# A change to a kernel

A Trainium2 kernel in raw Bass. Each change is traced through the code before it is run; then its result is given, and at the end why.

## The inputs

From the reference program:

~~~python
D_MODEL = 1024
BATCH = 1
SEQ = 256
DEPTH = 1
CHUNK = 64
RWKV_HEAD_DIM = 64
RWKV_WIDTH = D_MODEL
RWKV_HEADS = RWKV_WIDTH // RWKV_HEAD_DIM
CONV_WIDTH = D_MODEL
CONV_KERNEL = 31
DECAY_LORA = D_MODEL // 16
A_LORA = D_MODEL // 16
V_LORA = D_MODEL // 32
G_LORA = D_MODEL // 8
D_FF = -(-8 * D_MODEL // (3 * 256)) * 256
N_IN_COLS = 3 * RWKV_WIDTH + 2 * CONV_WIDTH + 2 * D_MODEL
RMS_EPS = 1e-6
LN_EPS = 1e-5
GN_EPS = 64e-5
DEPTH_2 = 2
N_MIXERS = 2
N_SSD = (DEPTH_2 + 1) // 2
N_FOX = DEPTH_2 // 2
EPS = 1e-6
SSD_EXPAND = 2
SSD_D_INNER = SSD_EXPAND * D_MODEL
SSD_HEAD_DIM = 64
SSD_HEADS = SSD_D_INNER // SSD_HEAD_DIM
SSD_GROUPS = 4
SSD_HPG = SSD_HEADS // SSD_GROUPS
SSD_STATE = 128
SSD_CONV = 4
SSD_CHUNK = 128
SSD_CONV_DIM = SSD_D_INNER + 2 * SSD_GROUPS * SSD_STATE
SSD_IN_DIM = SSD_D_INNER + SSD_CONV_DIM + SSD_HEADS
FOX_HEAD_DIM = 64
FOX_HEADS = D_MODEL // FOX_HEAD_DIM
FOX_D = FOX_HEADS * FOX_HEAD_DIM
FOX_IN_DIM = 4 * FOX_D + FOX_HEADS
def setup_inputs(seed=0):
    out = dict(first_inputs(seed))
    for name, value in second_inputs(seed + 1).items():
        if name != "x":
            out[name + "_2"] = value
    return out
def setup_inputs(seed=0):
    import zlib
    import numpy as np
    out = dict(_drawn_inputs(seed))
    spreads = {}
    factors = {'decay_w1': 4.08,
     'decay_w2': 4.126,
     'k_k': 2.744,
     'gn_b': 8.0,
     'conv_b': 4.208,
     'conv_ln_b': 8.0,
     'mix_norm_g_2': 6.533,
     'ffn_norm_g_2': 8.0,
     'ssd_conv_b_2': 7.052,
     'ssd_d_2': 145.309,
     'ssd_norm_g_2': 8.0,
     'fox_b_f_2': 12.407,
     'fox_q_norm_g_2': 88.845,
     'fox_k_norm_g_2': 34.262,
     'ffn_conv_b_2': 8.0,
     'final_norm_g_2': 22.673}
    for name, (base, spread) in spreads.items():
        noise = np.random.default_rng([zlib.crc32(name.encode()), seed]).standard_normal(out[name].shape)
        drawn = base * np.exp(spread * noise) if base else spread * noise
        out[name] = __import__('jax').numpy.asarray(drawn.astype(out[name].dtype))
    for name, factor in factors.items():
        out[name] = (out[name] * factor).astype(out[name].dtype)
    return out
~~~

## The kernel

This version passes the check below. Parts that the changes do not touch are left out, as marked.

~~~python
from contextlib import ExitStack
import concourse.bass as bass
from concourse import mybir
F32 = mybir.dt.float32
F32R = mybir.dt.float32r
ALU = mybir.AluOpType
ACT = mybir.ActivationFunctionType
AX_X = mybir.AxisListType.X
P = 128
T = 256
D = 1024
KC = D // P
FF = 2816
FC = FF // P
UNIT_COLS = 512
M_PER_UNIT = UNIT_COLS // P
LOOKAHEAD = 3
EXP_MINUS_HALF = 0.6065306597126334
RMS_EPS, LN_EPS, GN_EPS = 1e-6, 1e-5, 64e-5
# ... lines 20 to 22 left out
CONV_TAPS = 31
SSD_INNER, SSD_HEADS, SSD_GROUPS, SSD_TAPS = 2048, 32, 4, 4
SSD_Z, SSD_XBC = SSD_INNER // P, (SSD_INNER + 2 * SSD_GROUPS * P) // P
FOX_HEADS = 16
# ... lines 27 to 34 stand in the diff
        g = u % self.k_split
        return sum(self.nkc[:g])
def params_of(a):
    out = []
# ... lines 39 to 45 stand in the diff
        n = flat.shape[0] // P
        out.append((name, n, flat.rearrange("(n p) -> n p", p=P)))
    return out
def build(nc, a, out):
    ctx = ExitStack()
    with ctx:
        sems = {}
        def sem(name):
            if name not in sems:
                sems[name] = ctx.enter_context(nc.semaphore(name))
            return sems[name]
        def sb(name, shape, dt=F32):
            return ctx.enter_context(nc.sbuf_tensor(name, shape, dt))
        raw = [sb(f"raw{i}", [P, KC, UNIT_COLS]) for i in range(2)]
        w_hi = [sb(f"w_hi{i}", [P, KC, P], F32R) for i in range(M_PER_UNIT)]
        w_lo = [sb(f"w_lo{i}", [P, KC, P], F32R) for i in range(M_PER_UNIT)]
        x_res = sb("x_res", [P, KC, T])
        x_hi_base = nc.sbuf_base
        x_hi = sb("x_hi", [P, KC, T], F32R)
        x_lo = sb("x_lo", [P, KC, T], F32R)
        sub_base = nc.sbuf_base
        sub = sb("sub", [P, 12, T])
        arena_base = nc.sbuf_base
        pj = sb("pj", [P, 96, T])
# ... lines 70 to 78 left out
        rstd = sb("rstd", [P, T])
# ... lines 80 to 139 left out
        act_hi = nc.alloc_sbuf_tensor_at("act_hi", [P, FC, T], F32R, offset=arena_base)
        act_lo = nc.alloc_sbuf_tensor_at("act_lo", [P, FC, T], F32R, offset=arena_base + FC * T * 4)
# ... lines 142 to 171 left out
        key_bias = [pj[:, 40:48, :].rearrange("p a b -> p (a b)").rearrange("p (h k) -> p h k", k=P),
                    pj[:, 80:96, :]]
        v_tok = pj[:, 48:56, :].rearrange("p a b -> p (a b)").rearrange("p (c f) -> p c f", c=2)
        NS, FOX_UNITS, O_GROUP = 4, 16, 4
        sc = [pj[:, 56 + 2 * i:58 + 2 * i, :] for i in range(NS)]
        pt = [pj[:, 64 + 2 * i:66 + 2 * i, :].rearrange("p a b -> p (a b)") for i in range(NS)]
        fox_stat = pj[:, 72, :].rearrange("p (s h) -> p s h", h=2 * FOX_UNITS)
        fox_w = pj[:, 73, 0:KC * FOX_HEADS].rearrange("p (k n) -> p k n", n=FOX_HEADS)
        def fox_unit(i):
            q, r = divmod(i, O_GROUP)
# ... lines 182 to 188 stand in the diff
            v = uv[c % 2][CHUNK:2 * CHUNK, :].rearrange("p (m r h v) -> p r m h v", m=2, r=4, h=2)
            return v[:, r].rearrange("p m h v -> p m (h v)")
        def u_out(r):
            return pb[4][quarter[r], 0:T].rearrange("p (m n) -> p m n", m=2)
        acs_dram = nc.dram_tensor("acs_dram", [3, SSD_HEADS, P], F32, kind="Internal").ap()
        sub_in = nc.dram_tensor("sub_in", [CHUNK, P, CHUNK], F32, kind="Internal").ap()
        cum_dram = nc.dram_tensor("cum_dram", [FOX_HEADS, T], F32, kind="Internal").ap()
        HALF = UNIT_COLS // 2
        halves = (slice(0, HALF), slice(HALF, UNIT_COLS))
        def cols(ap, first):
            v = ap.rearrange("(k p) n -> p k n", p=P)
            return lambda u: [(c, v[:, :, bass.ds(first + UNIT_COLS * u + c.start, HALF)]) for c in halves]
        def gate_up(g, up):
            parts = [w.rearrange("(k p) n -> p k n", p=P) for w in (g, up)]
            return lambda u: [(c, v[:, :, bass.ds(HALF * u, HALF)]) for c, v in zip(halves, parts)]
        def k_split(ap, nkc, parts):
            v = ap.rearrange("(k p) n -> p k n", p=P)
            def source(u):
# ... lines 207 to 212 stand in the diff
        up2, down2 = a["ffn_w_up_2"], a["ffn_w_down_2"]
        L = {}
        order = []
        def layer(name, sources, nkc, **kw):
            L[name] = Layer(name, sources, nkc, **kw)
            order.append(L[name])
        def lora_in(u):
            return [(slice(0, 64), a["decay_w1"][0].rearrange("(k p) n -> p k n", p=P)),
# ... lines 221 to 231 left out
        layer("down0", k_split(a["ffn_w_down"][0], down_kc, 3), down_kc * 2, k_split=3)
        layer("ssd_z", cols(a["ssd_w_in_2"][0], 0), [KC] * 4)
        layer("ssd_xbc", cols(a["ssd_w_in_2"][0], SSD_INNER), [KC] * 6)
        layer("ssd_out", k_split(a["ssd_w_out_2"][0], [8, 8], 2), [8, 8] * 2, k_split=2)
        layer("up1", gate_up(up2[0][:, 0:FF], up2[0][:, FF:2 * FF]), [KC] * 11)
        layer("down1", k_split(down2[0], down_kc, 3), down_kc * 2, k_split=3)
        layer("fox_qk", cols(a["fox_w_in_2"][0], 0), [KC] * 4)
        layer("fox_v", cols(a["fox_w_in_2"][0], 2 * D), [KC] * 2)
# ... lines 240 to 246 stand in the diff
        for ly in order:
            ly.u0, ly.item0, ly.evac0 = unit, item, evac
            ly.landed, ly.free = ([], []), ([], [])
            for u in range(len(ly)):
                s = unit % 2
                for half in range(2):
                    landed[s][half] += 16 * ly.dmas[half]
                    ly.landed[half].append(landed[s][half])
                    ly.free[half].append(occupant[s][half])
                    occupant[s][half] = ("w_lo_ready", item + M_PER_UNIT // 2 * (half + 1))
                unit += 1
                item += M_PER_UNIT
                if u % ly.k_split == ly.k_split - 1:
                    evac += M_PER_UNIT
            ly.item1, ly.evac1 = item, evac
        def units(eng, ly, body, lead=0):
            n = len(ly)
            pairs = (n - lead - 2) // 2 if n >= 6 and ly.k_split == 1 else 0
# ... lines 265 to 274 left out
        BANKS = M_PER_UNIT
# ... lines 276 to 280 left out
        def pe_layer(pe, ly, hi, lo, in_ready, in_base, hook=None, after_two=None, halfway=None, high_first=False):
            def body(u, p, last):
                part = u % ly.k_split if isinstance(u, int) else 0
                k0, nk = (ly.first_k(u), ly.nkc[u]) if isinstance(u, int) else (0, KC)
# ... lines 285 to 287 left out
                if halfway and isinstance(u, int) and u == 0:
# ... lines 289 to 291 left out
                    for k in range(nk):
# ... lines 293 to 295 left out
                        for m in range(done):
                            if k == 0:
                                pe.wait_ge(sem("w_lo_ready"), ly.item0 + m + 1)
# ... lines 299 to 301 left out
                            mm = pe.matmul(o, w_lo[m][:, k, :], hi[:, k, :], start=False, stop=k == nk - 1)
                            if k == nk - 1:
                                mm.then_inc(sem("block_done"), 1)
                if high_first and isinstance(u, int) and u == 0:
                    done = LOOKAHEAD
                    for m in range(done):
                        pe.wait_ge(sem("evac_done"), ly.evac0 + m + 1)
                        pe.wait_ge(sem("w_lo_ready"), ly.item0 + m + 1)
# ... lines 310 to 314 left out
                    for m in range(done):
                        for k in range(nk):
                            if m == 0:
                                pe.wait_ge(sem(in_ready), in_base + k + 1)
                            mm = pe.matmul(pb[m][:, 0:T], w_hi[m][:, k, :], lo[:, k, :], start=False, stop=k == nk - 1)
                        mm.then_inc(sem("block_done"), 1)
                    after_two()
                for m in range(done, M_PER_UNIT):
                    pe.wait_ge(sem("w_lo_ready"), ly.item0 + M_PER_UNIT * u + m + 1)
                    if first:
                        pe.wait_ge(sem("evac_done"), ly.evac0 + M_PER_UNIT * group + m + 1)
                    for k in range(nk):
                        if isinstance(u, int) and u < ly.k_split and m == 0:
                            pe.wait_ge(sem(in_ready), in_base + k0 + k + 1)
                        o = pb[m][:, 0:T]
                        pe.matmul(o, w_hi[m][:, k, :], hi[:, k0 + k, :], start=first and k == 0, stop=False)
                        pe.matmul(o, w_hi[m][:, k, :], lo[:, k0 + k, :], start=False, stop=False)
                        mm = pe.matmul(o, w_lo[m][:, k, :], hi[:, k0 + k, :], start=False, stop=final and k == nk - 1)
                    mm.then_inc(sem("block_done"), 1)
                    if after_two and not done and isinstance(u, int) and (u, m) == (0, 1):
                        after_two()
# ... lines 336 to 341 stand in the diff
            if m % (M_PER_UNIT // 2) == 0:
                half = m // (M_PER_UNIT // 2)
                act.wait_ge(sem(f"landed{s}{half}"), nth(ly, u, p, ly.landed[half]))
# ... lines 345 to 356 stand in the diff
                split(eng, ly, 0, 0, m)
        def split_next(split, eng, ly, nxt, u, p, m, last):
            if m + LOOKAHEAD < M_PER_UNIT:
                split(eng, ly, u, p, m + LOOKAHEAD)
            elif not last:
                split(eng, ly, u + 1, (p + 1) % 2, m + LOOKAHEAD - M_PER_UNIT)
            elif nxt:
                split(eng, nxt, 0, 0, m + LOOKAHEAD - M_PER_UNIT)
        def act_layer(act, ly, hook=None, lead=0, nxt=None, begin=None):
# ... lines 366 to 373 left out
        def dve_layer(dve, ly, out_block, hook=None, rest_last=False, nxt=None, begin=None, lead=0):
            def body(u, p, last):
                for m in range(M_PER_UNIT):
                    at_first = begin and isinstance(u, int) and u + m == 0
                    if not rest_last or at_first:
                        split_next(dve_rest, dve, ly, nxt, u, p, m, last)
                    if at_first:
                        begin()
                    if not isinstance(u, int) or u % ly.k_split == ly.k_split - 1:
                        dve.wait_ge(sem("block_done"), ly.item0 + M_PER_UNIT * u + m + 1 + BANKS)
                        out_block(u // ly.k_split if isinstance(u, int) else u, m)
                    if rest_last and not at_first:
                        split_next(dve_rest, dve, ly, nxt, u, p, m, last)
                    if hook:
                        hook(u, m)
            units(dve, ly, body, 2 if begin else lead)
        def par_col(name, i):
            c = col[name]
            return par[:, c + i:c + i + 1] if isinstance(i, int) else par[:, bass.ds(c + i, 1)]
        def tile(base, i):
            return pj[:, base + i, :]
        class Chain:
            def __init__(self, eng, name):
                self.eng, self.sem, self.n = eng, sem(name), 0
# ... lines 398 to 402 left out
            def link(self, ins):
                self.go(ins)
                self.sync()
        X_BASE = {0: 0, 1: 4 * KC, 2: 5 * KC, 3: 6 * KC, 4: 7 * KC, "fox": 8 * KC, 5: 9 * KC}
        RSTD_NORM, RSTD_BRANCH = (1, 3, 5, 6, 7, 8, 9), (2, 4)
# ... lines 408 to 416 left out
        def load_params(eng, tiles, signal, share=slice(None)):
            for t, p0, m, src in list(param_pieces(tiles))[share]:
                eng.dma_start(par_tok[p0:p0 + m, t, :], src).then_inc(sem(signal), 16)
# ... lines 420 to 426 left out
        def _(sp):
            sp.dma_start(x_tok, a["x"][0].rearrange("(c p) d -> p c d", p=P)).then_inc(sem("x_loaded"), 16)
            load_params(sp, range(1), "par_first", slice(0, PAR_SHARE))
            for ly in order:
                s0 = ly.u0 % 2
                def body(u, p, last):
# ... lines 433 to 439 stand in the diff
                            sp.wait_ge(sem("w_lo_ready"), ly.item0 + M_PER_UNIT * (u - 2) + M_PER_UNIT // 2 * (half + 1))
# ... lines 441 to 453 stand in the diff
                    sp.dma_start(heads_col[0:FOX_HEADS, 2:3], a["fox_b_f_2"][0].rearrange("(h a) -> h a", a=1)).then_inc(sem("small_loaded"), 16)
                    for h in range(2):
                        for i, name in enumerate(("fox_q_norm_g_2", "fox_k_norm_g_2")):
                            sp.dma_start(fox_g[64 * h:64 * h + 64, i:i + 1], a[name][0].rearrange("(d a) -> d a", a=1)).then_inc(sem("small_loaded"), 16)
                        sp.dma_start(d_rows[64 * h:64 * h + 64, :], a["ssd_d_2"][0].rearrange("(a h) -> a h", a=1).broadcast_to([64, SSD_HEADS])).then_inc(sem("small_loaded"), 16)
                if ly is order[0]:
                    for u in range(len(ly)):
                        if u == 2:
                            load_params(sp, range(1, par_tiles), "par_loaded")
                        body(u, u % 2, False)
                    for i, (n, rows) in enumerate((("decay_w2", slice(0, 64)), ("a_2", slice(64, 128)), ("g_2", slice(0, 128)))):
# ... lines 465 to 474 stand in the diff
            go, sync, link = ch.go, ch.sync, ch.link
            link(pool.memset(ident[:, :], 0.0))
            link(pool.affine_select(out=ident[:, :], in_=ident[:, :], compare_op=ALU.not_equal, fill=1.0, base=0,
# ... lines 478 to 502 left out
            def add_squares(n):
                def add(i, j):
                    link(pool.tensor_tensor(sub[:, i:i + 2, :], sub[:, i:i + 2, :], sub[:, j:j + 2, :], ALU.add))
                for i in (0, 4):
                    pool.wait_ge(sem("sq_ready"), KC * n + i + 4)
# ... lines 508 to 534 left out
            def decay_piece(i):
                c, hq = divmod(i, 8)
                src = acs_dram[c].rearrange("(a h) l -> a (h l)", a=1)[:, 4 * P * hq:4 * P * hq + 4 * P]
# ... lines 538 to 548 left out
            for h in range(2):
                src = acs_dram[2].rearrange("(a m t) l -> t a m l", a=1, t=2)[h]
# ... lines 551 to 568 left out
            silu_tiles(L["up2"], 2)
        @block.scalar
        def _(act):
# ... lines 572 to 574 left out
            def log_exp():
                act.preload_act_table_set("natural_log_exp_and_others")
# ... lines 577 to 581 left out
                    act.wait_ge(sem("x_ready"), KC * n + k + 1)
                    act.activation(x_hi[:, k, :], x_res[:, k, :], ACT.Copy, scale=par_col(name, o + k)).then_inc(sem("x_hi_ready"), 1)
                    if n and k:
                        act.activation(sub[:, k - 1, :], x_res[:, k - 1, :], ACT.Square).then_inc(sem("sq_ready"), 1)
# ... lines 586 to 588 left out
                    act.activation(sub[:, k, :], x_res[:, k, :], ACT.Square).then_inc(sem("sq_ready"), 1)
# ... lines 590 to 593 left out
                act.activation(rstd[:, :], rs[:, :], ACT.Exp, scale=-0.5).then_inc(sem("rstd_ready"), 1)
            def norm_root(n, bank=7):
                act.wait_ge(sem("ssq_done"), n + 1)
                inverse_root(bank)
# ... lines 598 to 600 left out
            def mix_keep(i, tiles):
                for k in tiles:
                    first = L["rk"].evac0 + KC * i if i < 2 else L["v"].evac0
                    act.wait_ge(sem("evac_done"), first + k + 1 + BANKS)
                    act.activation(slot((R, K, V)[i])[:, k, :], unmixed[i][:, k, :], ACT.Copy,
                                   scale=keep[:, KC * i + k:KC * i + k + 1]).then_inc(sem("mix_kept"), 1)
# ... lines 607 to 626 left out
            def lora_evac(f, dst, bias):
                for j in range(4):
# ... lines 629 to 631 left out
                    if bias:
                        go(act.activation(slot(dst)[:, 2 * j, :], bank[:, 0:T], ACT.Sigmoid, bias=par_col(bias, 2 * j)))
                        act.activation(slot(dst)[:, 2 * j + 1, :], bank[:, T:2 * T], ACT.Sigmoid,
                                       bias=par_col(bias, 2 * j + 1)).then_inc(sem("lora_ready"), 1)
# ... lines 636 to 640 left out
            def v_stages(u, m):
# ... lines 642 to 652 left out
                if i == 3:
                    sync()
                    act.wait_ge(sem("lora_ready"), 8)
                    for k in range(KC):
                        act.activation(rate_tmp[:, k, :], slot(A)[:, k, :], ACT.Identity, scale=par_col("k_a", k),
                                       bias=keep[:, 3 * KC + k:3 * KC + k + 1]).then_inc(sem("mix_kept"), 1)
# ... lines 659 to 763 left out
            def y_heads(u, m):
                if (u, m) == (0, 1):
                    act.wait_ge(sem("pool_stages"), GN_ROOTED)
                    for k in range(KC):
                        act.activation(slot(R)[:, k, :], slot(R)[:, k, :], ACT.Identity, scale=par_col("gn_w", k),
                                       bias=par_col("gn_b", k)).then_inc(sem("gn_root"), 1)
# ... lines 770 to 782 left out
            def branch_squares(i, first, tiles):
                for k in tiles:
                    act.wait_ge(sem("evac_done"), first + k + 1 + BANKS)
                    act.activation(sub[:, k, :], tile(64 if i else 0, k), ACT.Square).then_inc(sem("osq_ready"), 1)
# ... lines 787 to 798 left out
            def ffn(n, up, down, nxt=None, down_hook=None):
                src = g_tile if n == 0 else c_tile
                def sig(u, m):
                    if n == 0:
                        act.wait_ge(sem("evac_done"), up.evac0 + M_PER_UNIT * u + m + 1 + BANKS)
                    else:
                        act.wait_ge(sem("glu_gate"), FC * (n - 1) + 2 * u + m + 1)
                    act.activation(s_tile[m], src[m], ACT.Silu).then_inc(sem("glu_silu_raw"), 1)
                def head(u, m):
                    act.wait_ge(sem("evac_done"), up.evac0 + M_PER_UNIT * u + m + 3 + BANKS)
                    j = 2 * u + m
                    o = act_hi[:, j, :] if isinstance(u, int) else act_hi[:, bass.ds(j, 1), :].rearrange("p a b -> p (a b)")
                    act.activation(o, a_tile[m], ACT.Copy).then_inc(sem("act_hi_ready"), 1)
                def hook(u, m):
                    if m == 1:
                        sig(u, 0)
                        sig(u, 1)
# ... lines 816 to 823 stand in the diff
                    branch_squares(1, first, [m])
                if u == len(L["down0"]) - 1 and m >= 2:
                    branch_squares(1, first, [M_PER_UNIT + m - 2])
            ffn(0, L["up0"], L["down0"], L["ssd_z"], down0_hook)
            post_norm(1, L["down0"].evac0, 7)
            norm_in(2)
            def z_sigmoids(u):
                act.wait_ge(sem("evac_done"), L["ssd_z"].evac0 + M_PER_UNIT * (u + 1) + BANKS)
# ... lines 832 to 838 left out
            def xbc_hook(u, m):
# ... lines 840 to 842 left out
                act.wait_ge(sem("evac_done"), L["ssd_xbc"].evac0 + j + 1 + BANKS)
                act.activation(tile_of(j), conv_in[m], ACT.Identity, scale=par_col("ssd_conv_w_2", (SSD_TAPS - 1) * SSD_XBC + j),
                               bias=par_col("ssd_conv_b_2", j)).then_inc(sem("xbc_begun"), 1)
# ... lines 846 to 849 left out
            def step_sizes():
                log_exp()
                act.wait_ge(sem("small_loaded"), 16 * 12)
# ... lines 853 to 855 left out
                act.activation(dt_e, dt_e, ACT.Ln, bias=1.0).then_inc(sem("log_ready"), 1)
# ... lines 857 to 953 left out
            def gate_sigmoid(g):
                act.wait_ge(sem("evac_done"), L["fox_g"].evac0 + BANKS + O_GROUP * (g + 1))
                t = gate_t[:, O_GROUP * g:O_GROUP * (g + 1), :]
                act.activation(t, t, ACT.Sigmoid).then_inc(sem("fox_gate"), 1)
            for i in range(FOX_UNITS + 2):
                if i < FOX_UNITS:
# ... lines 960 to 962 left out
                    for h in range(2):
                        x = c + 2 * h
                        ins = act.activation(sc[s][:, h, 0:n], sc[s][:, h, 0:n], ACT.Exp, bias=fox_stat[:, 0, x:x + 1],
                                             accum_out=fox_stat[:, 1, x:x + 1])
# ... lines 967 to 970 left out
                if i >= 2:
# ... lines 972 to 976 left out
                    act.activation(pt[s][:, 0:n], pb[2 + j % 2][:, 0:n], ACT.Copy).then_inc(sem("pt_ready"), 1)
# ... lines 978 to 982 left out
                    gate_sigmoid(1)
            for k in range(KC):
                o_head(k)
# ... lines 986 to 998 stand in the diff
            go, sync, link = ch.go, ch.sync, ch.link
            stt, tt, ts = dve.scalar_tensor_tensor, dve.tensor_tensor, dve.tensor_scalar
            def norm_rest(n):
                name, o = NORMS[n]
                for k in range(KC):
                    dve.wait_ge(sem("x_hi_ready"), X_BASE[n] + k + 1)
                    stt(x_lo[:, k, :], x_res[:, k, :], par_col(name, o + k), x_hi[:, k, :].bitcast(F32),
                        ALU.mult, ALU.subtract).then_inc(sem("x_lo_ready"), 1)
            def norm_scale(n):
                dve.wait_ge(sem("rstd_ready"), RSTD_NORM[n])
            def scaled(dst):
                def out_block(u, m):
                    j = M_PER_UNIT * u + m
                    o = dst(j) if isinstance(u, int) else pj[:, bass.ds(j + dst(None), 1), :].rearrange("p a b -> p (a b)")
                    tt(o, pb[m][:, 0:T], rstd[:, :], ALU.mult).then_inc(sem("evac_done"), 1)
# ... lines 1014 to 1016 left out
            for k in range(KC):
                dve.wait_ge(sem("x_turned"), k // 2 + 1)
                dve.tensor_copy(x_res[:, k, :], pb[3 + k // 2][:, T * (k % 2):T * (k % 2) + T]).then_inc(sem("x_ready"), 1)
# ... lines 1020 to 1032 left out
            ts(keep[:, 0:3 * KC], par[:, col["mu_rkv"]:col["mu_rkv"] + 3 * KC], -1.0, 1.0, ALU.mult, ALU.add).then_inc(sem("lora_steps"), 1)
# ... lines 1034 to 1115 left out
            def lower_parts():
                sync()
                for c in range(NCHUNK):
                    dve.wait_ge(sem("lab_done"), c + 1)
                    dst = lab_t[:, 16 * c:16 * c + 16, :].rearrange("s (m h) t -> s h m t", h=2)
# ... lines 1121 to 1166 left out
                    dve.wait_ge(sem("block_done"), L["z"].item0 + j + 1 + BANKS)
# ... lines 1168 to 1251 left out
                    tt(lo[:, k, :], slot(src)[:, k, :], hi[:, k, :].bitcast(F32), ALU.subtract).then_inc(sem("x_lo_ready"), 1)
# ... lines 1253 to 1296 left out
            def plain(dst):
                def out_block(u, m):
                    dve.tensor_copy(tile(dst, M_PER_UNIT * u + m), pb[m][:, 0:T]).then_inc(sem("evac_done"), 1)
                return out_block
            def post_norm(i, src, name):
                dve.wait_ge(sem("rstd_ready"), RSTD_BRANCH[i])
                n = ch.n
                for k in range(KC + 1):
                    if k < KC:
                        go(stt(tile(src, k), tile(src, k), par_col(name, k), rstd[:, :], ALU.mult, ALU.mult))
                    if k:
                        dve.wait_ge(sem("dve_chain"), n + k)
                        tt(x_res[:, k - 1, :], x_res[:, k - 1, :], tile(src, k - 1), ALU.add).then_inc(sem("x_ready"), 1)
# ... lines 1310 to 1312 left out
            def ffn(n, up, down, out_block, nxt=None):
                w = lambda tap, j: par_col("ffn_conv_w_2", (n - 1) * GLU_TAPS * FC + tap * FC + j)
                def hidden(u, m):
                    if m < 2:
                        tt(g_tile[m], pb[m][:, 0:T], rstd[:, :], ALU.mult).then_inc(sem("evac_done"), 1)
                        if n and m == 1:
                            glu_conv(u)
                    else:
                        dve.wait_ge(sem("glu_silu"), FC * n + 2 * u + m - 1)
                        tt(a_tile[m - 2], pb[m][:, 0:T], s_tile[m - 2], ALU.mult).then_inc(sem("evac_done"), 1)
                    if m == 3:
                        for i in range(2):
                            j = 2 * u + i
                            if isinstance(u, int):
                                hi_, lo_ = act_hi[:, j, :], act_lo[:, j, :]
                            else:
                                hi_, lo_ = (t[:, bass.ds(j, 1), :].rearrange("p a b -> p (a b)") for t in (act_hi, act_lo))
                            dve.wait_ge(sem("act_hi_ready"), FC * n + j + 1)
                            tt(lo_, a_tile[i], hi_.bitcast(F32), ALU.subtract).then_inc(sem("act_lo_ready"), 1)
                def glu_conv(u):
                    for s in range(GLU_TAPS):
                        for m in range(2):
                            j = 2 * u + m
                            if s == 0:
                                dve.wait_ge(sem("evac_done"), up.evac0 + M_PER_UNIT * u + m + 1 + BANKS)
                                ins = ts(c_tile[m], g_tile[m], w(2, j), par_col("ffn_conv_b_2", (n - 1) * FC + j), ALU.mult, ALU.add)
                            else:
                                dve.wait_ge(sem("glu_step"), 4 * (len(up) * (n - 1) + u) + 2 * s + m - 1)
# ... lines 1341 to 1347 stand in the diff
                ins.then_inc(sem("x_ready"), 1)
                dve.nop().then_inc(sem("evac_done"), 1)
            ffn(0, L["up0"], L["down0"], plain(64), L["ssd_z"])
            post_norm(1, 64, "post_ffn_norm")
            norm_rest(2)
            def gain_in(n):
                name, o = NORMS[n]
                for k in range(KC):
                    ts(x_gain[:, k, :], x_res[:, k, :], par_col(name, o + k), None, ALU.mult).then_inc(sem("gain_ready"), 1)
# ... lines 1357 to 1366 left out
            def xbc_block(u, m):
                dve.wait_ge(sem("xbc_conv"), M_PER_UNIT * u + m + 1)
                tt(conv_in[m], pb[m][:, 0:T], rstd[:, :], ALU.mult).then_inc(sem("evac_done"), 1)
# ... lines 1370 to 1387 left out
                dve.wait_ge(sem("small_loaded"), 16 * 12)
# ... lines 1389 to 1435 left out
            for i in range(17):
# ... lines 1437 to 1449 left out
                if i >= 1:
                    c, hq = divmod(i - 1, 8)
                    dve.wait_ge(sem("y_done"), i)
                    src = pb[2 + (i - 1) % 2][:, 0:T].rearrange("p (m l) -> p m l", l=P)
# ... lines 1454 to 1519 left out
                tt(x_lo[:, k, :], o_fox[:, k, :], x_hi[:, k, :].bitcast(F32), ALU.subtract).then_inc(sem("x_lo_ready"), 1)
# ... lines 1521 to 1540 left out
            for i in range(FOX_UNITS + 6):
                if i < FOX_UNITS:
# ... lines 1543 to 1549 left out
                    tt(sc[s][:, :, 0:n], pb[i % 2][:, 0:2 * n].rearrange("p (h k) -> p h k", k=n),
                       key_bias[qc][:, heads[0]:heads[1] + 1:2, 0:n], ALU.add).then_inc(sem("masked"), 1)
                if i == 0:
                    v_rows(1)
                if i % 2 and i < FOX_UNITS:
                    j = i // 2
                    dve.wait_ge(sem("block_done"), L["fox_g"].item0 + j + 1 + BANKS)
                    tt(gate_t[:, j, :], pb[5][:, 0:T], rstd[:, :], ALU.mult).then_inc(sem("evac_done"), 1)
# ... lines 1558 to 1565 left out
                    o_gate((i - 9) // O_GROUP)
                if FOX_UNITS <= i < FOX_UNITS + O_GROUP:
                    o_rest(i - FOX_UNITS)
            for k in range(O_GROUP, KC):
# ... lines 1570 to 1584 stand in the diff
            def sum_squares(n, bank=7):
                pe.wait_ge(sem("sq_added"), n + 1)
                mm(pb[bank][:, 0:T], ones[:, :], sub[:, 0, :], start=True, stop=True).then_inc(sem("ssq_done"), 1)
            def sum_tiles(n, bank=7):
                for k in range(KC):
                    pe.wait_ge(sem("sq_ready"), KC * n + k + 1)
                    ins = mm(pb[bank][:, 0:T], ones[:, :], sub[:, k, :], start=k == 0, stop=k == KC - 1)
                ins.then_inc(sem("ssq_done"), 1)
# ... lines 1593 to 1600 left out
            def turn(o, i):
                n = i.shape[0]
                return pe.transpose(o, i, ident[0:n, 0:n])
            for i in range(BANKS):
                pe.nop().then_inc(sem("block_done"), 1)
            pe.wait_ge(sem("const_ready"), 1)
            pe.wait_ge(sem("x_loaded"), 16)
            for k in range(KC):
                for c in range(2):
                    ins = turn(pb[3 + k // 2][:, T * (k % 2) + P * c:T * (k % 2) + P * c + P], x_tok[:, c, P * k:P * k + P])
                if k % 2:
                    ins.then_inc(sem("x_turned"), 1)
            pe.wait_ge(sem("par_first"), 16 * n_pieces(range(1)))
            turn(pb[1][:, 0:P], par_tok[:, 0, :]).then_inc(sem("par_turned"), 1)
# ... lines 1615 to 1626 left out
            def lora_products(f):
                rows, src, mid = lora_rows[f]
                if f == 0:
                    pe.wait_ge(sem("small_loaded"), 16 * 3)
# ... lines 1631 to 1671 left out
                    pe.wait_ge(sem("w_lo_ready"), ly.item0 + j + 1)
# ... lines 1673 to 1678 left out
                    ins.then_inc(sem("block_done"), 1)
# ... lines 1680 to 1891 left out
                    pe.wait_ge(sem("small_loaded"), 16 * 13)
# ... lines 1893 to 1923 left out
            for i in range(FOX_UNITS + 3):
# ... lines 1925 to 1937 left out
                if i % 2 == 0 and i < FOX_UNITS:
                    j = i // 2
                    pe.wait_ge(sem("w_lo_ready"), gates.item0 + j + 1)
                    pe.wait_ge(sem("evac_done"), gates.evac0 + BANKS + j)
# ... lines 1942 to 1946 left out
                    ins.then_inc(sem("block_done"), 1)
# ... lines 1948 to 1957 left out
                if i >= 3:
# ... lines 1959 to 1967 left out
                    for h in range(2):
                        f = HEAD * heads[h]
                        o = HEAD * (heads[h] % (2 * O_GROUP))
                        for b in range(nb):
                            ins = mm(pb[4 + 3 * (q % 2)][:, o:o + HEAD],
                                     pt[s][:, P * (nb * h + b):P * (nb * h + b) + P], v_tok[:, b, f:f + HEAD], start=b == 0, stop=b == nb - 1)
                    ins.then_inc(sem("pv_done"), 1)
# ... lines 1975 to 1989 stand in the diff
    from concourse import mybir as _mybir
    from concourse.bass_utils import run_bass_kernel_spmd as _run
    nc = _bacc.Bacc("TRN2", target_bir_lowering=False, num_devices=1)
    arrays, args = {}, {}
# ... lines 1994 to 2003 left out
~~~

## The check

Each version is built for the chip and then run in the instruction-level simulator with its race detector on. The run must end, and the outputs must be finite and agree with the reference within bounds. A version can fail by a data race, a semaphore race, a deadlock, NaN or inf, wrong values, a read of memory that it has not written, or a refusal by the build. The simulator fills memory that was never written with NaN and refuses most reads of bytes that still belong to an earlier tile.

## Change 1, to the kernel above

~~~diff
--- before.py
+++ after.py
@@ -27,8 +27,8 @@
 GLU_TAPS = 3
 MASKED = -1e30
 class Layer:
-    def __init__(self, name, sources, nkc, k_split=1, dmas=(1, 1)):
-        self.name, self.sources, self.nkc, self.k_split, self.dmas = name, sources, nkc, k_split, dmas
+    def __init__(self, name, sources, nkc, k_split=1, dmas=(1, 1), by_k=False):
+        self.name, self.sources, self.nkc, self.k_split, self.dmas, self.by_k = name, sources, nkc, k_split, dmas, by_k
     def __len__(self):
         return len(self.nkc)
     def first_k(self, u):
@@ -39,7 +39,7 @@
     for name in ("pre_mix_norm", "post_mix_norm", "pre_ffn_norm", "post_ffn_norm", "mu_rkv", "mu_wag", "decay_w0",
                  "a_0", "k_k", "k_a", "r_k", "gn_w", "gn_b", "conv_dw", "conv_b", "conv_ln_w", "conv_ln_b",
                  "mix_norm_g_2", "ffn_norm_g_2", "ssd_conv_w_2", "ssd_conv_b_2", "ssd_norm_g_2",
-                 "ffn_conv_w_2", "ffn_conv_b_2", "final_norm_g_2"):
+                 "ffn_conv_w_2", "ffn_conv_b_2"):
         ap = a[name]
         names = " ".join(f"d{i}" for i in range(len(ap.shape)))
         flat = ap.rearrange(f"{names} -> ({names})")
@@ -182,7 +182,11 @@
             first = 2 * O_GROUP * (q // 2) + 4 * (r // 2) + r % 2
             return q % 2, (first, first + 2), 2 * O_GROUP * q + first % (2 * O_GROUP)
         pj4 = pj[:, :, :].rearrange("p (s k) t -> p s k t", k=KC)
-        y_tok = pj[:, 0:8, :].rearrange("p a b -> p (a b)").rearrange("p (c d) -> p c d", c=2)
+        x_last = pj[:, 48:56, :].rearrange("p a b -> p (a b)").rearrange("p (c d) -> p c d", c=2)
+        gain_last = pj[:, 56:60, :].rearrange("p a b -> p (a b)")
+        y_tok = pj[:, 60:68, :].rearrange("p a b -> p (a b)").rearrange("p (c d) -> p c d", c=2)
+        sq_last = sub[:, 10:12, :].rearrange("p a b -> p (a b)")
+        stat_last = pj[:, 68, 0:8].rearrange("p (s c) -> p s c", c=2)
         cum_neg = dt_z
         pb = [ctx.enter_context(nc.psum_tensor(f"pb{i}", [P, 512], F32)) for i in range(8)]
         def u_rows(c, r):
@@ -207,6 +211,13 @@
                 k0 = sum(nkc[:u % parts])
                 n0 = UNIT_COLS * (u // parts)
                 return [(c, v[:, k0:k0 + nkc[u % parts], n0 + c.start:n0 + c.stop]) for c in halves]
+            return source
+        def k_halves(ap, nkc, parts):
+            v = ap.rearrange("(k p) n -> p k n", p=P)
+            def source(u):
+                k0, nk = sum(nkc[:u % parts]), nkc[u % parts]
+                n0 = UNIT_COLS * (u // parts)
+                return [(k, v[:, k0 + k.start:k0 + k.stop, n0:n0 + UNIT_COLS]) for k in (slice(0, KC // 2), slice(KC // 2, nk))]
             return source
         w_in = a["w_in"][0]
         down_kc = [8, 7, 7]
@@ -240,7 +251,7 @@
         layer("fox_g", cols(a["fox_w_in_2"][0], 3 * D), [KC] * 2)
         layer("fox_out", cols(a["fox_w_out_2"][0], 0), [KC] * 2)
         layer("up2", gate_up(up2[1][:, 0:FF], up2[1][:, FF:2 * FF]), [KC] * 11)
-        layer("down2", k_split(down2[1], down_kc, 3), down_kc * 2, k_split=3)
+        layer("down2", k_halves(down2[1], down_kc, 3), down_kc * 2, k_split=3, by_k=True)
         landed = [[0, 0], [0, 0]]
         unit, item, evac = 0, 0, 0
         occupant = [[None, None], [None, None]]
@@ -336,6 +347,14 @@
                     if hook:
                         hook(u, m)
             units(pe, ly, body, lead=2)
+        def piece(ly, w, nk, m):
+            if not ly.by_k:
+                return w[:, 0:nk, :]
+            return w[:, :, :].rearrange("p k n -> p (k n)").rearrange("p (k n) -> p k n", n=UNIT_COLS)[:, 0:min(2, nk - 2 * m), :]
+        def raw_piece(ly, s, nk, m):
+            if not ly.by_k:
+                return raw[s][:, 0:nk, m * P:(m + 1) * P]
+            return raw[s][:, 2 * m:min(2 * m + 2, nk), :]
         def act_head(act, ly, u, p, m):
             s = (ly.u0 + p) % 2
             nk = ly.nkc[u] if isinstance(u, int) else KC
@@ -345,12 +364,12 @@
             if ly.name == "lora_in" and m == 2:
                 act.wait_ge(sem("lora_steps"), 5)
             act.wait_ge(sem("block_done"), ly.item0 + M_PER_UNIT * u + m + 1)
-            act.activation(w_hi[m][:, 0:nk, :], raw[s][:, 0:nk, m * P:(m + 1) * P], ACT.Copy).then_inc(sem("w_hi_ready"), 1)
+            act.activation(piece(ly, w_hi[m], nk, m), raw_piece(ly, s, nk, m), ACT.Copy).then_inc(sem("w_hi_ready"), 1)
         def dve_rest(dve, ly, u, p, m):
             s = (ly.u0 + p) % 2
             nk = ly.nkc[u] if isinstance(u, int) else KC
             dve.wait_ge(sem("w_hi_ready"), ly.item0 + M_PER_UNIT * u + m + 1)
-            dve.tensor_tensor(w_lo[m][:, 0:nk, :], raw[s][:, 0:nk, m * P:(m + 1) * P], w_hi[m][:, 0:nk, :].bitcast(F32),
+            dve.tensor_tensor(piece(ly, w_lo[m], nk, m), raw_piece(ly, s, nk, m), piece(ly, w_hi[m], nk, m).bitcast(F32),
                               ALU.subtract).then_inc(sem("w_lo_ready"), 1)
         def ahead(split, eng, ly):
             for m in range(LOOKAHEAD):
@@ -433,7 +452,7 @@
                     s = (ly.u0 + p) % 2
                     nk = ly.nkc[u] if isinstance(u, int) else KC
                     for half in range(2):
-                        parts = [x for x in ly.sources(u) if x[0].start // HALF == half]
+                        parts = ly.sources(u)[half:half + 1] if ly.by_k else [x for x in ly.sources(u) if x[0].start // HALF == half]
                         if not parts:
                             continue
                         if not isinstance(u, int):
@@ -441,13 +460,16 @@
                         elif ly.free[half][u]:
                             sp.wait_ge(sem(ly.free[half][u][0]), ly.free[half][u][1])
                         for c, src in parts:
-                            sp.dma_start(raw[s][:, 0:nk, c], src).then_inc(sem(f"landed{s}{half}"), 16)
+                            dst = raw[s][:, c, :] if ly.by_k else raw[s][:, 0:nk, c]
+                            sp.dma_start(dst, src).then_inc(sem(f"landed{s}{half}"), 16)
                 if ly.name == "down0":
                     sp.wait_ge(sem("w_lo_ready"), L["up0"].item1)
                     sp.dma_start(dt_w, a["ssd_w_in_2"][0].rearrange("(k p) n -> p k n", p=P)[:, :, 5120:5120 + SSD_HEADS]).then_inc(sem("dt_w_loaded"), 16)
                 if ly.name == "down1":
                     sp.wait_ge(sem("w_lo_ready"), L["up1"].item1)
                     sp.dma_start(fox_w, a["fox_w_in_2"][0].rearrange("(k p) n -> p k n", p=P)[:, :, 4 * D:4 * D + FOX_HEADS]).then_inc(sem("small_loaded"), 16)
+                if ly.name == "down2":
+                    sp.dma_start(gain_last, a["final_norm_g_2"].rearrange("(a d) -> a d", a=1).broadcast_to([P, D])).then_inc(sem("small_loaded"), 16)
                 if ly.name == "conv_out":
                     for i, name in enumerate(("ssd_dt_bias_2", "ssd_a_log_2")):
                         sp.dma_start(heads_col[:, i:i + 1], a[name][0].rearrange("(h a) -> h a", a=1)).then_inc(sem("small_loaded"), 16)
@@ -465,10 +487,12 @@
                         sp.dma_start(w2[rows, D * i:D * i + D], a[n][0]).then_inc(sem("small_loaded"), 16)
                 else:
                     units(sp, ly, body)
-            for c in range(2):
-                sp.wait_ge(sem("y_tok_ready"), 2 * (c + 1))
-                sp.dma_start(out[0, c * P:(c + 1) * P, :], y_tok[:, c, :]).then_inc(sem("out_done"), 16)
-            sp.wait_ge(sem("out_done"), 32)
+            for i in range(4):
+                c, b = divmod(i, 2)
+                half = slice(UNIT_COLS * b, UNIT_COLS * b + UNIT_COLS)
+                sp.wait_ge(sem(f"y_tok_ready{b}"), c + 1)
+                sp.dma_start(out[0, c * P:(c + 1) * P, half], y_tok[:, c, half]).then_inc(sem("out_done"), 16)
+            sp.wait_ge(sem("out_done"), 64)
         @block.gpsimd
         def _(pool):
             ch = Chain(pool, "pool_chain")
@@ -816,8 +840,27 @@
                     if m == 3:
                         head(u, 0)
                         head(u, 1)
+                    if n == 2 and isinstance(u, int) and (u, m) == (8, 2):
+                        residual_rows()
                 act_layer(act, up, hook, nxt=down, begin=lambda: norm_root((1, 3, 5)[n]))
                 act_layer(act, down, down_hook, nxt=nxt)
+            def residual_rows():
+                for i in range(4):
+                    act.wait_ge(sem("x_turned"), 4 + i + 1)
+                    act.activation(x_last[:, i // 2, UNIT_COLS * (i % 2):UNIT_COLS * (i % 2) + UNIT_COLS], pb[4 + i][:, :], ACT.Copy).then_inc(sem("res_ready"), 1)
+            def row_squares(b, c):
+                act.wait_ge(sem("x_ready"), 6 * KC + 2 * b + c + 1)
+                if b == 1:
+                    act.wait_ge(sem("sq_ready"), 6 * KC + 2)
+                act.activation(sq_last, x_last[:, c, UNIT_COLS * b:UNIT_COLS * b + UNIT_COLS], ACT.Square,
+                               accum_out=stat_last[:, b, c:c + 1]).then_inc(sem("sq_ready"), 1)
+            def down2_hook(u, m):
+                if (u, m) == (0, 3):
+                    log_exp()
+                if (u, m) == (3, 2):
+                    row_squares(0, 0)
+                    act.wait_ge(sem("sq_ready"), 6 * KC + 1)
+                    row_squares(0, 1)
             def down0_hook(u, m):
                 first = L["down0"].evac0
                 if u == L["down0"].k_split:
@@ -986,13 +1029,19 @@
             act_layer(act, L["fox_out"], nxt=L["up2"])
             act.wait_ge(sem("block_done"), L["fox_out"].item1 + BANKS)
             norm_in(5)
-            ffn(2, L["up2"], L["down2"])
-            for k in range(KC):
-                if k == 0:
-                    log_exp()
-                act.wait_ge(sem("x_ready"), KC * 6 + k + 1)
-                act.activation(sub[:, k, :], x_res[:, k, :], ACT.Square).then_inc(sem("sq_ready"), 1)
-            norm_root(6)
+            ffn(2, L["up2"], L["down2"], down_hook=down2_hook)
+            for c in range(2):
+                if c:
+                    act.wait_ge(sem("sq_ready"), 6 * KC + 3)
+                row_squares(1, c)
+                act.wait_ge(sem("row_bias"), 1)
+                act.wait_ge(sem("sq_ready"), 6 * KC + 3 + c)
+                link(act.activation(stat_last[:, 3, c:c + 1], stat_last[:, 1, c:c + 1], ACT.Ln, scale=1.0 / D, bias=stat_last[:, 2, c:c + 1]))
+                act.activation(stat_last[:, 3, c:c + 1], stat_last[:, 3, c:c + 1], ACT.Exp, scale=-0.5).then_inc(sem("rstd_ready"), 1)
+                act.wait_ge(sem("rstd_ready"), RSTD_NORM[5] + c + 1)
+                act.wait_ge(sem("row_gained"), 3 + c)
+                y = y_tok[:, c, UNIT_COLS:D]
+                act.activation(y, y, ACT.Copy, scale=stat_last[:, 3, c:c + 1]).then_inc(sem("y_tok_ready1"), 1)
         @block.vector
         def _(dve):
             ch = Chain(dve, "dve_chain")
@@ -1341,7 +1390,8 @@
                                 ins = stt(c_tile[m][:, s:T], g_tile[m][:, 0:T - s], w(2 - s, j), c_tile[m][:, s:T], ALU.mult, ALU.add)
                             ins.then_inc(sem("glu_gate" if s == GLU_TAPS - 1 else "glu_step"), 1)
                 dve_layer(dve, up, hidden, rest_last=True, nxt=down, begin=lambda: norm_scale((1, 3, 5)[n]))
-                dve_layer(dve, down, out_block, nxt=nxt)
+                if not down.by_k:
+                    dve_layer(dve, down, out_block, nxt=nxt)
             def residual(u, m):
                 x = x_res[:, M_PER_UNIT * u + m, :]
                 ins = tt(x, x, pb[m][:, 0:T], ALU.add)
@@ -1570,15 +1620,42 @@
                 o_rest(k)
             dve_layer(dve, L["fox_out"], residual, nxt=L["up2"])
             norm_rest(5)
-            ffn(2, L["up2"], L["down2"], residual)
-            dve.wait_ge(sem("x_ready"), KC * 7)
-            norm_scale(6)
-            for k in range(KC):
-                stt(tile(16, k), x_res[:, k, :], par_col("final_norm_g_2", k), rstd[:, :], ALU.mult, ALU.mult).then_inc(sem("y_ready"), 1)
-            for i in range(4):
-                c, b = divmod(i, 2)
-                dve.wait_ge(sem("x_turned"), 4 + i + 1)
-                dve.tensor_copy(y_tok[:, c, 512 * b:512 * b + 512], pb[3 + i][:, :]).then_inc(sem("y_tok_ready"), 1)
+            ffn(2, L["up2"], L["down2"], None)
+            def gain_rows(b, c):
+                half = slice(UNIT_COLS * b, UNIT_COLS * b + UNIT_COLS)
+                dve.wait_ge(sem("x_ready"), 6 * KC + 2 * b + c + 1)
+                tt(y_tok[:, c, half], x_last[:, c, half], gain_last[:, half], ALU.mult).then_inc(sem("row_gained"), 1)
+            def add_rows(b, c):
+                t = x_last[:, c, UNIT_COLS * b:UNIT_COLS * b + UNIT_COLS]
+                tt(t, t, pb[4 + 2 * b + c][:, :], ALU.add).then_inc(sem("x_ready"), 1)
+            ly = L["down2"]
+            n_units = len(ly)
+            for u in range(n_units):
+                for m in range(M_PER_UNIT):
+                    split_next(dve_rest, dve, ly, None, u, u % 2, m, u == n_units - 1)
+                    if (u, m) == (ly.k_split - 1, M_PER_UNIT - 1):
+                        dve.wait_ge(sem("res_ready"), 4)
+                        dve.wait_ge(sem("block_done"), ly.item0 + M_PER_UNIT * ly.k_split + BANKS)
+                        for c in range(2):
+                            add_rows(0, c)
+                    if (u, m) == (ly.k_split, 1):
+                        dve.wait_ge(sem("small_loaded"), 16 * 14)
+                        for c in range(2):
+                            gain_rows(0, c)
+                    if (u, m) == (ly.k_split + 1, 1):
+                        dve.wait_ge(sem("sq_ready"), 6 * KC + 2)
+                        ts(stat_last[:, 2, :], stat_last[:, 0, :], 1.0 / D, RMS_EPS, ALU.mult, ALU.add).then_inc(sem("row_bias"), 1)
+            dve.wait_ge(sem("rows_done"), 1)
+            add_rows(1, 0)
+            gain_rows(1, 0)
+            dve.wait_ge(sem("block_done"), ly.item1 + BANKS)
+            add_rows(1, 1)
+            gain_rows(1, 1)
+            for c in range(2):
+                dve.wait_ge(sem("rstd_ready"), RSTD_NORM[5] + c + 1)
+                dve.wait_ge(sem("row_gained"), 2)
+                y = y_tok[:, c, 0:UNIT_COLS]
+                ts(y, y, stat_last[:, 3, c:c + 1], None, ALU.mult).then_inc(sem("y_tok_ready0"), 1)
         @block.tensor
         def _(pe):
             mm = pe.matmul
@@ -1975,15 +2052,40 @@
                 if i >= 8 and (i - 8) % O_GROUP == 0:
                     o_turns((i - 8) // O_GROUP)
             pe_layer(pe, L["fox_out"], x_hi, x_lo, "x_lo_ready", X_BASE["fox"], halfway=lambda: o_turns(3))
-            pe_layer(pe, L["up2"], x_hi, x_lo, "x_lo_ready", X_BASE[5], after_two=lambda: sum_squares(5), high_first=True)
-            pe_layer(pe, L["down2"], act_hi, act_lo, "act_lo_ready", FC * 2)
-            sum_tiles(6)
-            for i in range(4):
-                c, b = divmod(i, 2)
-                pe.wait_ge(sem("y_ready"), 4 * b + 4)
-                for r in range(4):
-                    ins = turn(pb[3 + i][:, P * r:P * r + P], tile(16, 4 * b + r)[:, P * c:P * c + P])
-                ins.then_inc(sem("x_turned"), 1)
+            def residual_turns(u, m):
+                if not (isinstance(u, int) and (u, m) == (8, 0)):
+                    return
+                pe.wait_ge(sem("rstd_ready"), RSTD_NORM[5])
+                for i in range(4):
+                    c, b = divmod(i, 2)
+                    for r in range(4):
+                        ins = turn(pb[4 + i][:, P * r:P * r + P], x_res[:, 4 * b + r, P * c:P * c + P])
+                    ins.then_inc(sem("x_turned"), 1)
+            pe_layer(pe, L["up2"], x_hi, x_lo, "x_lo_ready", X_BASE[5], residual_turns, after_two=lambda: sum_squares(5), high_first=True)
+            ly = L["down2"]
+            pe.wait_ge(sem("res_ready"), 4)
+            def row_products(u, sides):
+                n, part = divmod(u, ly.k_split)
+                k0, nk = ly.first_k(u), ly.nkc[u]
+                for m in range(M_PER_UNIT):
+                    pe.wait_ge(sem("w_lo_ready"), ly.item0 + M_PER_UNIT * u + m + 1)
+                    for k in range(2 * m, min(2 * m + 2, nk)):
+                        if n == 0:
+                            pe.wait_ge(sem("act_lo_ready"), FC * 2 + k0 + k + 1)
+                        hi, lo = (piece(ly, w[m], nk, m)[:, k - 2 * m, :] for w in (w_hi, w_lo))
+                        for c in sides:
+                            t, o = slice(P * c, P * c + P), pb[4 + 2 * n + c][:, :]
+                            mm(o, act_hi[:, k0 + k, t], hi, start=part == 0 and k == 0, stop=False)
+                            mm(o, act_hi[:, k0 + k, t], lo, start=False, stop=False)
+                            ins = mm(o, act_lo[:, k0 + k, t], hi, start=False, stop=part == ly.k_split - 1 and k == nk - 1)
+                    if 1 in sides:
+                        ins.then_inc(sem("block_done"), 1)
+                if 1 not in sides:
+                    ins.then_inc(sem("rows_done"), 1)
+            for u in range(len(ly) - 1):
+                row_products(u, (0, 1))
+            row_products(len(ly) - 1, (0,))
+            row_products(len(ly) - 1, (1,))
 def kernel(**inputs):
     import numpy as _np
     import concourse.bacc as _bacc
~~~

### Trace

1. The hunks in order.
 - `Layer`: new field `by_k`.
 - `params_of`: `final_norm_g_2` leaves the parameter tiles.
 - New views: `x_last` (pj 48:56), `gain_last` (56:60), `y_tok` (60:68), `stat_last` (tile 68), `sq_last` (sub 10:12).
 - `k_halves` and `by_k=True`: down2's weights arrive in `raw` split by k instead of by column.
 - `piece`, `raw_piece`, `act_head`, `dve_rest`: down2's pieces are two k rows by 512 columns.
 - SP: DMA parts and destinations for `by_k`, the gain load on `small_loaded`, four output stores.
 - ACT: `residual_rows`, `row_squares`, `down2_hook`, and a new tail using `sq_ready`, `rstd_ready` and `y_tok_ready1`.
 - DVE: own down2 loop with `add_rows` and `gain_rows` on `x_ready`, `row_gained`, `row_bias` and `y_tok_ready0`.
 - PE: `residual_turns` into banks 4..7, then `row_products` with activations stationary, `block_done` and `rows_done`.

2. Does `small_loaded` still add up? The first layer gives 3. The `conv_out` block gives 2 + 1 + 2*(2+1) = 9, so 12, which matches the waits on `16 * 12`. Down1 gives 13, which matches `16 * 13`. Down2 adds one more, and DVE waits `16 * 14`. The totals agree.

3. Shapes of the pieces. `w_hi[m]` is [P, 8, 128] = 1024 elements, viewed as [P, 2, 512], and `[:, 0:min(2, nk - 2 * m), :]` gives 2 rows, or 1 for nk=7, m=3. `raw_piece` takes `2*m : min(2*m+2, nk)`, the same size. PE reads `piece(...)[:, k - 2 * m, :]` with 512 moving columns into a 512-wide bank, which is one fp32 bank, the limit that the Trainium skill's PSUM page gives. Stationary `act_hi[:, k0 + k, t]` is 128 by 128. These are legal.

4. Does the landed wait match the new split? `act_head` waits `landed{s}{half}` at m=0 and m=2. Half 0 is k 0..3, read by m=0,1; half 1 is k 4..nk-1, read by m=2,3. One DMA per half agrees with `dmas=(1, 1)`. Arrival is covered.

5. The other direction: when may SP overwrite `raw[s]`? For integer u, SP runs `sp.wait_ge(sem(ly.free[half][u][0]), ly.free[half][u][1])`. The table is filled in printed, unchanged lines: `ly.free[half].append(occupant[s][half])` and `occupant[s][half] = ("w_lo_ready", item + M_PER_UNIT // 2 * (half + 1))`. So half 0 is taken as free after items m=0,1 of the previous occupant, and half 1 after m=2,3. Down2 has 6 units and `k_split=3`, so `pairs` is 0 and every u is an integer that takes this branch.

6. The first trip, down2 u=0, half 0. Up2 has 11 units, so unit 10 lies in the other slot, and slot s was last held by up2 unit 9. Its items are up2.item0+36 to +39. The wait is `w_lo_ready >= up2.item0 + 38`, which says that m=0 and m=1 of unit 9 are split. The DMA then writes `raw[s][:, c, :]` with c = slice(0, 4): k 0..3, all 512 columns.

7. Who still reads those bytes? Up2 is not `by_k`, so `raw_piece` for m=2 is `raw[s][:, 0:8, 256:384]` and for m=3 `raw[s][:, 0:8, 384:512]`. ACT reads them for `w_hi`, and DVE for `w_lo`. DVE issues m=2 and m=3 after the second increment that the SP wait counts. So at the moment the wait passes, rows k 0..3 of columns 256:512 may still be awaited by ACT and by DVE, and the DMA writes exactly those.

8. Could another SP instruction close it? SP's earlier wait for up2 unit 10 concerns unit 8 in the other slot. Between up2 and down2, SP only issues the `gain_last` load, which carries no wait. The half-1 wait, at `item0 + 40`, stands after the half-0 DMA in the `for half in range(2)` loop. Nothing orders the pair.

9. The second trip, u=1: the slot of up2 unit 10, wait `item0 + 42`, with m=2,3 (items 42 and 43) unread. The same hole. At u=2 the previous occupant is down2 u=0, also split by k, so m=0,1 read only k 0..3 and the rule fits. The fault is confined to the layer boundary, on the two first units.

10. Banks. `residual_turns` waits `rstd_ready` at `RSTD_NORM[5]` = 8, after bank 7's sum of squares was used. PE writes banks 4..7 at unit 8, while up2 accumulates in 0..3. ACT copies each after `x_turned` 5..8, and PE waits `res_ready` 4 before down2 writes there. Both loops cover unit 8 as an integer: pairs is 3 with a lead of 2, or 4 with none. This closes.

11. Counts in the tail. `x_ready` stands at 48 after fox_out, and `add_rows` raises it to 49..52 in the order (0,0), (0,1), (1,0), (1,1), which equals `6 * KC + 2 * b + c + 1`. `sq_ready` goes 49..52 from ACT alone. `rstd_ready` goes 9 and 10. `row_gained` reaches 3 and 4 for half 1, as ACT waits. `out_done` gets 4*16 = 64. No mismatch.

12. Deadlock? DVE at (4,1) waits `sq_ready` 50, which ACT raises in its hook at (3,2), after `x_ready` 50 from DVE at (2,3). At (2,3) DVE waits for units 0..2, all of whose splits it has issued. For the last unit, `rows_done` comes from side 0 and `block_done` from side 1, both after splits that no later wait gates. No cycle appears.

13. Tile use: the places of `g_tile`, `s_tile`, `c_tile` and `a_tile` are in left-out lines, and so is whether ACT binds `link`. Neither is judged here.

14. Weighing: the counts, shapes and banks hold. The load path does not: down2's first half-0 DMAs are granted by a column-half count while they write all columns. The missing order holds on every schedule and is in the detector's reach, before any wrong weights could show in the output. The forecast is a data race on `raw`.

Verdict before the run: it fails with a data race (chance of passing: 4 in 100).

### Result

The version failed with a data race.

~~~text
RaceCondition: Single-core race (core 0)
WRITE(raw0) without proper synchronization with prior op READ(raw0) which is Activation instruction #1160, but this WRITE is only synchronized with Activation instructions through #1155. The current op is SDMA packets on HWDGE queue of SP (qSPDynamicHW) engines 0,1,2,3,4,5,6,7,8,9,10,11,12,13,14,15 (#218 on engine 0).
Prior Instruction I-3292 : ACT Activation wait:S[block_done]>=355 out=[dt.float32r@w_hi2_set:[[1024, 128], [1, 1024]]] in=[dt.float32@raw0_set+256:[[4096, 128], [512, 8], [1, 128]], 0, 1, 0] func=ActivationFunctionType.Copy  update:S[w_hi_ready]++1
Current Instruction I-548 :  SP DMACopy wait:S[w_lo_ready]>=354 out=[dt.float32@raw0_set:[[4096, 128], [512, 4], [1, 512]]] in=[dt.float32@in_ffn_w_down_2_dram_set+2883584:[[1024, 128], [131072, 4], [1, 512]]] queue=qSPDynamicHW mode=Copy oob_is_err=True cce_op=AluOpType.bypass single_packet=False ant_dge_precooked=True  update:S[landed00]+=16
~~~

## Trying a fix

Steps 6 and 7 found it: the SP write of raw0 k 0..3 waits `w_lo_ready` >= 354 (up2.item0 + 38), while ACT instruction #1160 reads raw0 at offset 256, piece m=2. A repair must await all four pieces, for units 0 and 1 (step 9).

~~~diff
--- before.py
+++ after.py
@@ -264,5 +264,5 @@
                     landed[s][half] += 16 * ly.dmas[half]
                     ly.landed[half].append(landed[s][half])
-                    ly.free[half].append(occupant[s][half])
+                    ly.free[half].append(occupant[s][1 if ly.by_k and u < 2 else half])
                     occupant[s][half] = ("w_lo_ready", item + M_PER_UNIT // 2 * (half + 1))
                 unit += 1
~~~

Both halves of down2's units 0 and 1 now wait for `up2.item0 + 40` and `+ 44`. At each append `occupant[s][1]` still holds the previous occupant. DVE issues those splits before any split that needs the new load, so no cycle appears, and no semaphore total changes. The remaining risk is a second fault in the new tail or an overlap with tiles placed in left-out lines; the printed counts agree, which favours passing. Chance of passing: 85 in 100.

The patched version passed the check.

The run confirms that the longer wait closes the reported race and that nothing else in the simulated kernel then fails; the patched version was not run on a chip. It cures the fault and adds only needed order: half 0 of down2's units 0 and 1 gives up its start before pieces 2 and 3 are split. A column-split layer placed after a `by_k` layer would need the same care, but down2 is last in `order`.

## Why change 1 failed

The rule comes from the code: a free count must cover every reader of the bytes that the next load overwrites. Before the change both layers split `raw` by column, so the count for half 0 covered half 0's bytes. `by_k` moves the half boundary, while the table still counts column halves.

DVE raises `w_lo_ready` after waiting `w_hi_ready`, so the longer count covers both readers. A chip could be harmed: the Trainium skill's overview calls unsynchronised access to the same memory a real hazard, and the DMA may replace weights still to be read (not run).

The trace in hindsight. The forecast before the first run was right, by the reported cause. Steps 6 to 8 decided it, and they hold. The DVE read of step 7 and step 9's second unit are not reported, and no run tested them alone; the same patch covers both. Step 10's unit-8 claim rested partly on the left-out body of `units`, and step 13 left the tile places and ACT's `link` open. The patched version passed with only this line altered, which supports those points and steps 10 to 12 for the simulator, not for the chip.

To carry over. When a change alters which bytes one half of a shared buffer holds for one layer, check the first loads after the layer boundary: the free count must cover every reader of the old layout whose bytes the new half overwrites.
